# A change to a kernel

A Trainium2 kernel in raw Bass. Each change is traced through the code before it is run; then its result is given, and at the end why.

## The inputs

From the reference program:

~~~python
D_MODEL = 1024
BATCH = 1
SEQ = 512
DEPTH = 1
HGRN_HEADS = 4
HGRN_HEAD_DIM = 128
HGRN_WIDTH = HGRN_HEADS * HGRN_HEAD_DIM
HGRN_CHUNK = 64
FOX_HEADS = 8
FOX_HEAD_DIM = 64
FOX_WIDTH = FOX_HEADS * FOX_HEAD_DIM
FOX_QBLOCK = 128
PEER_HEADS = 8
PEER_DK = 256
PEER_DK_HALF = PEER_DK // 2
N_KEYS = 128
N_EXPERTS = N_KEYS * N_KEYS
PEER_TOPK = 16
PEER_CHUNK = 128
RMS_EPS = 1e-6
_IN_SIZES = (HGRN_WIDTH, HGRN_WIDTH, HGRN_WIDTH, HGRN_WIDTH,
             FOX_WIDTH, FOX_WIDTH, FOX_WIDTH, FOX_HEADS,
             D_MODEL, D_MODEL)
IN_WIDTH = sum(_IN_SIZES)
IN_SPLITS = tuple(int(v) for v in np.cumsum(_IN_SIZES)[:-1])
kernel_name = "hgrn2_fox_gated_peer_block"
_drawn_inputs = setup_inputs
def setup_inputs(seed: int = 0) -> dict:
    key = jax.random.key(seed)
    ks = jax.random.split(key, 16)
    f32 = jnp.float32
    nrm = lambda k, shape, s: jax.random.normal(k, shape, f32) * s
    return {
        "x": nrm(ks[0], (BATCH, SEQ, D_MODEL), 1.0),
        "norm_mix_w": 1.0 + nrm(ks[1], (DEPTH, D_MODEL), 0.02),
        "w_in": nrm(ks[2], (DEPTH, D_MODEL, IN_WIDTH), D_MODEL ** -0.5),
        "hgrn_lb_logits": nrm(ks[3], (DEPTH + 1, HGRN_WIDTH), 0.5),
        "hgrn_norm_w": 1.0 + nrm(ks[4], (DEPTH, HGRN_WIDTH), 0.02),
        "fox_f_bias": 2.0 + nrm(ks[5], (DEPTH, FOX_HEADS), 0.5),
        "w_branch_hgrn": nrm(ks[6], (DEPTH, HGRN_WIDTH, D_MODEL), HGRN_WIDTH ** -0.5),
        "w_branch_fox": nrm(ks[7], (DEPTH, FOX_WIDTH, D_MODEL), FOX_WIDTH ** -0.5),
        "w_out": nrm(ks[8], (DEPTH, D_MODEL, D_MODEL), D_MODEL ** -0.5),
        "norm_ffn_w": 1.0 + nrm(ks[9], (DEPTH, D_MODEL), 0.02),
        "peer_w_q": nrm(ks[10], (DEPTH, D_MODEL, PEER_HEADS * PEER_DK), D_MODEL ** -0.5),
        "peer_sub_keys": nrm(ks[11], (DEPTH, PEER_HEADS, 2, N_KEYS, PEER_DK_HALF), PEER_DK_HALF ** -0.5),
        "peer_u": nrm(ks[12], (DEPTH, N_EXPERTS, D_MODEL), D_MODEL ** -0.5),
        "peer_v": nrm(ks[13], (DEPTH, N_EXPERTS, D_MODEL), 0.5),
        "norm_final_w": 1.0 + nrm(ks[14], (D_MODEL,), 0.02),
    }
def setup_inputs(seed=0):
    import zlib
    import numpy as np
    out = dict(_drawn_inputs(seed))
    spreads = {}
    factors = {'hgrn_norm_w': 3.012, 'norm_final_w': 2.874}
    for name, (base, spread) in spreads.items():
        noise = np.random.default_rng([zlib.crc32(name.encode()), seed]).standard_normal(out[name].shape)
        drawn = base * np.exp(spread * noise) if base else spread * noise
        out[name] = __import__('jax').numpy.asarray(drawn.astype(out[name].dtype))
    for name, factor in factors.items():
        out[name] = (out[name] * factor).astype(out[name].dtype)
    return out
~~~

## The kernel

This version passes the check below. Parts that the changes do not touch are left out, as marked.

~~~python
import concourse.bass as bass
from concourse import mybir
from contextlib import ExitStack
F32 = mybir.dt.float32
F32R = mybir.dt.float32r
BF16 = mybir.dt.bfloat16
U32 = mybir.dt.uint32
ALU = mybir.AluOpType
ACT = mybir.ActivationFunctionType
AX = mybir.AxisListType
P = 128
D = 1024
T = 512
KD = D // P
NT = T // P
# ... lines 16 to 18 left out
PH = 8
NK = 128
NC = NK
TOPK = 16
EPS = 1e-6
W = KD * P
LOWEST = -3.0e38
RAW, SPL, RING = 4, 8, 4
LEAD = 4
# ... lines 28 to 42 left out
WO0 = BR0 + KD
WQ0 = WO0 + KD
NQ = PH * 2
U0 = WQ0 + NQ
V0 = U0 + NC
# ... lines 48 to 50 left out
EV_OFFX, EV_OFFY, EV_DIAG, EV_OUT, EV = 2, 3, 9, 10, 11
# ... lines 52 to 64 left out
TB = 32
QUAD = 4
TS = 3
DT = T - P
S0 = TS * P
# ... lines 70 to 76 stand in the diff
LAST = 2
KEPT = 8
# ... lines 79 to 102 left out
def build(nc, xT, w_in, w_ff, c_head, norm_mix, lb_logits, hgrn_norm, fox_bias, w_a, w_b, w_out, norm_ffn, w_q, keys,
          u_t, u_rows, v_tab, norm_final, c_f32, c_mask, c_iota, y):
# ... lines 105 to 111 stand in the diff
    def sem(name):
        return outer.enter_context(nc.semaphore(name))
    with outer:
        raw = sb(outer, "raw", [P, RAW, W])
# ... lines 116 to 121 left out
        bank = [outer.enter_context(nc.psum_tensor(f"bank{i}", [P, T], F32)) for i in range(6)]
# ... lines 123 to 126 left out
        def spl(n, part, cols):
            s = spl_slot(n)
            return spl_a[:, part, s, cols] if s < RING else spl_b[:, part, s - RING, cols]
# ... lines 130 to 135 stand in the diff
            if n < BR0:
                return w_in[:, COLS[n]:COLS[n] + P].rearrange("(k p) c -> p k c", p=P)
            if n < WO0:
# ... lines 139 to 145 left out
            if n < V0:
                return u_t[n - U0, :, :]
# ... lines 148 to 154 stand in the diff
                dst = raw[:, s, :].rearrange("p (k c) -> p k c", k=KD)
                sp.dma_start(dst[:, 0:4, :], w_a[:, c:c + P].rearrange("(k p) c -> p k c", p=P)) \
# ... lines 157 to 162 left out
            else:
                sp.dma_start(raw[:, s, :], unit_source(n)).then_inc(unit_loaded[s], 16)
# ... lines 165 to 168 left out
        def split_hi(eng, n):
            s = n % RAW
            eng.wait_ge(unit_loaded[s], 16 * loads_before(n, s))
            if spl_before(n) is not None:
                eng.wait_ge(unit_used, last_step(spl_before(n)) + 1)
            eng.activation(spl(n, 0, slice(0, W)), raw[:, s, :], ACT.Copy).then_inc(hi_done, 1)
        def split_lo(eng, n):
            eng.wait_ge(hi_done, n + 1)
            eng.tensor_tensor(spl(n, 1, slice(0, W)), raw[:, n % RAW, :],
                              spl(n, 0, slice(0, W)).bitcast(F32), ALU.subtract).then_inc(lo_done, 1)
# ... lines 179 to 190 left out
        ctx = ExitStack()
        with ctx:
# ... lines 193 to 282 left out
            def gpsimd_mixers(pool):
# ... lines 284 to 287 left out
                pool.wait_ge(lo_done, 2)
# ... lines 289 to 300 left out
                for n in range(N_IN):
                    split_lo(pool, n + LEAD)
                    if n == FF0 + 1:
# ... lines 304 to 307 left out
                        pool.tensor_tensor(ff[:, 1, :], ff[:, 1, :], negc[:, :], ALU.add).then_inc(ff_abs, 1)
# ... lines 309 to 312 left out
                    if n == FF0 + 5:
                        pool.wait_ge(lo_done, n + LEAD + 1)
# ... lines 315 to 366 left out
            def hgrn_exp(act_e, e):
                if e >= EV * HH:
                    return
                h, kind = divmod(e, EV)
# ... lines 371 to 390 left out
            def scalar_mixers(act_e):
# ... lines 392 to 395 left out
                for k in range(KD):
# ... lines 397 to 399 left out
                    if k == 1:
# ... lines 401 to 404 left out
                        act_e.activation(spl(0, 0, half_cols[1]), raw[:, 0, half_cols[1]], ACT.Copy) \
                            .then_inc(hi_done, 1)
# ... lines 407 to 420 left out
                for n in range(N_IN):
                    if n >= EARLY and unit_of_step(n) is not None:
                        split_hi(act_e, unit_of_step(n))
                    p, part = divmod(n - FX_STEP0, 3)
# ... lines 425 to 472 left out
            def vector_mixers(dve):
# ... lines 474 to 478 left out
                for k in range(KD):
# ... lines 480 to 483 left out
                    if k == 1:
                        dve.wait_ge(first_hi, 1)
                        dve.tensor_tensor(spl(0, 1, half_cols[0]), raw[:, 0, half_cols[0]],
                                          spl(0, 0, half_cols[0]).bitcast(F32), ALU.subtract).then_inc(first_lo, 1)
# ... lines 488 to 512 left out
                def pre1(e):
# ... lines 514 to 523 left out
                    dve.tensor_tensor(o[:, :, 0, :], mid, c[:, :, 0, :], ALU.subtract).then_inc(hg_diff, 1)
# ... lines 525 to 549 left out
                def post(e):
                    h, kind = divmod(e, EV)
# ... lines 552 to 583 left out
                for n in range(N_IN):
                    pr = pbank(n)
                    if n - 3 in ON_STEP:
                        h = ON_STEP.index(n - 3)
                        dve.wait_ge(on_mm, h + 1)
                        dve.tensor_scalar(cum[:, h, :], mean_bank(h), 1.0 / P, EPS,
                                          ALU.mult, ALU.add).then_inc(on_mean, 1)
# ... lines 591 to 598 left out
                    if n == N_IN - 1:
                        for k in range(KD):
                            dve.wait_ge(ab_hi, k + 1)
                            dve.tensor_tensor(abs_[:, 1, k, :], ab[:, k, :], abs_[:, 0, k, :].bitcast(F32),
                                              ALU.subtract).then_inc(ab_lo, 1)
# ... lines 604 to 629 left out
                    if HF0 < n <= HQ0:
                        f = n - 1
                        dve.wait_ge(f_sig, f + 1)
                        dve.tensor_scalar(cum[:, f, :], kk[:, f, :], lbt[:, 5, f:f + 1], lbt[:, 4, f:f + 1],
                                          ALU.mult, ALU.add).then_inc(f_ready, 1)
# ... lines 635 to 657 left out
                    if n == FF0 + 5:
                        dve.wait_ge(ff_log, 1)
                        dve.tensor_tensor_scan(negc[:, :], ff[:, 1, :], ff[:, 0, :], 0.0,
                                               ALU.mult, ALU.subtract).then_inc(ff_scan, 1)
# ... lines 662 to 666 left out
                    p, part = divmod(n - FX_STEP0, 3)
# ... lines 668 to 686 left out
            def tensor_mixers(pe):
                def project(n):
                    if n:
                        pe.wait_ge(lo_done, last_step(n) + 1)
# ... lines 691 to 693 left out
                    if HI0 <= n < FF0:
                        i, s0 = n % 4, (n & ~3) % SPL
                        t = slice(i * P, (i + 1) * P)
                        half = spl_a if s0 < RING else spl_b
# ... lines 698 to 701 left out
                    elif n == 0:
                        for k in range(KD):
# ... lines 704 to 706 left out
                            if k == 4:
                                pe.wait_ge(lo_done, 1)
# ... lines 709 to 720 left out
                def hgrn_mm(e):
                    h, kind = divmod(e, EV)
# ... lines 723 to 806 left out
                for n in range(N_IN):
# ... lines 808 to 820 left out
                    p, part = divmod(n - FX_STEP0, 3)
# ... lines 822 to 834 left out
        ctx = ExitStack()
        with ctx:
            abs_ = sb(ctx, "ab_split", [P, 2, KD, T], F32R)
            gate = sb(ctx, "gate", [P, 2, 2, T])
            part = sb(ctx, "part", [P, 2, T])
            mbuf = sb(ctx, "mbuf", [P, 2, T])
            xbuf = sb(ctx, "xbuf", [P, 2, T])
            sqb = sb(ctx, "sqb", [P, 2, T])
            nb = sb(ctx, "nb", [P, 2, T])
# ... lines 844 to 849 stand in the diff
            sg_ready, br_free, m_ready, m_hi, m_lo = (sem("sg_ready"), sem("br_free"), sem("m_ready"),
                                                      sem("m_hi"), sem("m_lo"))
            mchain = sem("mchain")
            h_ready, h_sq, h_sum, h_ms, h_mean, h_root = sem("h_ready"), sem("h_sq"), sem("h_sum"), sem("h_ms"), \
# ... lines 854 to 862 left out
            def sync_queries(sp):
                def gates(c):
# ... lines 865 to 875 left out
                for n in range(BR0, U0):
# ... lines 877 to 884 left out
                    if 0 <= c < KD - 2:
                        sp.wait_ge(h_ready, c + 1)
# ... lines 887 to 890 left out
                store_scores(sp, NQ - 2)
                store_scores(sp, NQ - 1)
# ... lines 893 to 898 stand in the diff
                    act_e.wait_ge(row_done, k + 1 if k < HH else HH)
                    if k >= HH:
                        act_e.wait_ge(fx_out, k - HH + 1)
                    act_e.activation(abs_[:, 0, k, :], ab[:, k, :], ACT.Copy).then_inc(ab_hi, 1)
                for n in range(BR0, U0):
# ... lines 904 to 911 left out
                    elif n < WQ0:
                        c = n - WO0
                        act_e.wait_ge(h_ready, c + 1)
# ... lines 915 to 921 left out
                        act_e.wait_ge(hw_ready, c + 1)
# ... lines 923 to 934 stand in the diff
                    dve.wait_ge(unit_used, BR0 + c + 1)
                    for b in range(2):
                        ins = dve.tensor_tensor(part[:, b, :], bank[2 * ((c + 1) % 2) + b][:, :], gate[:, c % 2, b, :],
# ... lines 938 to 943 left out
                    dve.tensor_tensor(act[:, 1, c, :], mbuf[:, c % 2, :], act[:, 0, c, :].bitcast(F32),
                                      ALU.subtract).then_inc(m_lo, 1)
                for c in range(KD):
                    dve.wait_ge(xres_in[c % 2], 16 * (c // 2 + 1))
                    dve.wait_ge(unit_used, WO0 + c + 1)
                    dve.tensor_tensor(ab[:, c, :], bank[4 + c % 2][:, :], xbuf[:, c % 2, :], ALU.add) \
                        .then_inc(h_ready, 1)
                    dve.wait_ge(h_ready, c + 1)
# ... lines 952 to 962 left out
                    dve.tensor_tensor(abs_[:, 1, c, :], mbuf[:, c % 2, :], abs_[:, 0, c, :].bitcast(F32),
                                      ALU.subtract).then_inc(hw_lo, 1)
                dve.wait_ge(h_ms, 1)
                dve.tensor_scalar(nb[:, 0, :], bank[6][:, :], 1.0 / D, EPS, ALU.mult, ALU.add).then_inc(h_mean, 1)
# ... lines 967 to 976 left out
                for j in range(NQ):
# ... lines 978 to 982 left out
                    if j < KD:
# ... lines 984 to 990 left out
                        dve.tensor_tensor(act[:, 1, j, :], mbuf[:, j % 2, :], act[:, 0, j, :].bitcast(F32),
                                          ALU.subtract).then_inc(x2_lo, 1)
# ... lines 993 to 995 left out
            def tensor_queries(pe):
                for c in range(KD):
                    n = BR0 + c
                    pe.wait_ge(lo_done, n + 1)
# ... lines 1000 to 1011 left out
                for c in range(KD):
                    n = WO0 + c
                    pe.wait_ge(lo_done, n + 1)
                    if c >= 2:
                        pe.wait_ge(h_ready, c - 1)
# ... lines 1017 to 1033 left out
                for j in range(NQ):
                    n = WQ0 + j
                    pe.wait_ge(lo_done, n + 1)
# ... lines 1037 to 1047 left out
                pe.wait_ge(lo_done, U0 + 1)
                pe.wait_ge(x2_lo, KD)
                pe.wait_ge(qt_ready, NQ - 1)
                unit_product(bank[0][:, 0:DT], U0, act, cols=slice(0, DT)).then_inc(unit_used, 1)
# ... lines 1052 to 1075 left out
        gates_in = mixbuf[:, 0:8 * DT].rearrange("p (s b c t) -> p s b c t", s=2, c=4, t=TB)
# ... lines 1077 to 1081 left out
        g_row = sb(outer, "g_row", [P, SLOTS])
        a_row = sb(outer, "a_row", [P, SLOTS])
        v_rows = v_tab.rearrange("a b d -> (a b) d")
        mix_in = [sem("mix_in0"), sem("mix_in1")]
        gelu_stored = [sem(f"gelu_stored{i}") for i in range(4)]
        expert_ready = sem("expert_ready")
        row_in = [sem(f"row_in{i}") for i in range(ROWS)]
        row_used = sem("row_used")
# ... lines 1090 to 1096 stand in the diff
            half, c = part_no % 2, expert_chunk(4 * part_no)
            for s in range(4):
                sp.wait_ge(gelu_stored[s], 16 * (c // 4 + 1))
            sp.dma_start(gelu_in[:, half, :, :], gelu_d[c:c + 4, :, :].rearrange("c p t -> p c t")) \
                .then_inc(mix_in[half], 16)
        def gather(pool, g):
            if g < SLOTS:
                pool.wait_ge(expert_ready, g // (2 * TOPK) + 1)
# ... lines 1105 to 1107 left out
            pool.indirect_dma_start(out=rows[:, g % ROWS, :], out_offset=None,
                                    in_=u_rows[:, :] if g < SLOTS else v_rows,
                                    in_offset=bass.IndirectOffsetOnAxis(ap=expert[:, s:s + 1], axis=0)) \
                .then_inc(row_in[g % ROWS], 16)
        def u_dot(dve, g, x):
            row = rows[:, g % ROWS, :]
# ... lines 1114 to 1116 left out
        ctx = ExitStack()
        with ctx:
# ... lines 1119 to 1124 left out
            top_i = sb(ctx, "top_i", [P, 2, 2, TOPK], U32)
            pair_v = sb(ctx, "pair_v", [P, 2, PH, TOPK])
            pair_i = sb(ctx, "pair_i", [P, 2, TOPK], U32)
# ... lines 1128 to 1135 stand in the diff
            hot_words = hot[:, :, :, :, :].rearrange("p q s t k -> p (q s t k)")
            acc = hot_words[:, 0:2 * D].rearrange("p (h d) -> p h d", h=2)
# ... lines 1138 to 1140 left out
            iota_in = sem("iota_in")
            sc_loaded = [sem(f"sc_loaded{i}") for i in range(PAIRS)]
            heads_read = sem("heads_read")
            z_free = sem("z_free")
# ... lines 1145 to 1150 stand in the diff
            def small(at):
                return bank[3][:, at:at + 4 * TOPK]
            iota = bank[3][:, 0:P]
            rank = small(P).bitcast(U32).rearrange("p (a s k) -> p a s k", a=2, s=2)
            key_f = small(P + 4 * TOPK).rearrange("p (a s k) -> p a s k", a=2, s=2)
            top_v0 = bank[3][:, P + 8 * TOPK:P + 10 * TOPK].rearrange("p (a k) -> p a k", a=2)
            gsum = bank[3][:, P + 10 * TOPK:P + 10 * TOPK + 2 * PH].rearrange("p (s h) -> p s h", s=2)
# ... lines 1158 to 1180 stand in the diff
                sem("row_sum"), sem("f_sq"), sem("f_bias"), sem("f_root"), sem("f_inv"), sem("f_wide"),
                sem("f_out"), sem("stored"))
# ... lines 1183 to 1188 left out
            def _(sp):
                def scores(m):
                    if m >= PAIRS:
                        sp.wait_ge(heads_read, m - PAIRS + 1)
                    sp.dma_start(scb[:, m % PAIRS, :, :, :].rearrange("p h s k -> p (h s) k"),
                                 scores_d[TILES[m // 4], :, 4 * (m % 4):4 * (m % 4) + 4, :]) \
                        .then_inc(sc_loaded[m % PAIRS], 16)
# ... lines 1196 to 1202 stand in the diff
                    for m in range(PAIRS, 16):
# ... lines 1204 to 1211 stand in the diff
                    if U0 + LOAD_LEAD + j < N_UNITS:
                        load_unit(sp, U0 + LOAD_LEAD + j)
                    if j == FINAL_W_AT:
                        sp.wait_ge(tk_slots, NT)
# ... lines 1216 to 1223 left out
                for i in range(TS):
                    for half in range(2):
# ... lines 1226 to 1229 left out
                        sp.dma_start(y[i * P:(i + 1) * P, half * T:(half + 1) * T],
                                     rows[:, i, half * T:(half + 1) * T]).then_inc(stored, 16)
# ... lines 1232 to 1242 stand in the diff
            def _(act_e):
                def weight_hi(j):
                    act_e.wait_ge(a_mult, j + 1)
                    if j >= AWS:
                        act_e.wait_ge(unit_used, V0 + j - AWS + 1)
                    act_e.activation(aws[:, 0, j % AWS, :], aw[:, j % 2, :], ACT.Copy).then_inc(a_hi, 1)
                for j in range(NC):
                    n = U0 + j
                    split_hi(act_e, n + LEAD)
                    act_e.wait_ge(unit_used, n + 1)
# ... lines 1253 to 1259 stand in the diff
                    act_e.activation(z, bank[j % 2][:, 0:DT], ACT.Gelu).then_inc(z_free, 1)
                    for q in range(NQUAD):
                        if QUAD_AT[q] != j:
# ... lines 1263 to 1265 left out
                        if at == 0 and b >= 2:
                            act_e.wait_ge(stage_stored[b % 2], 16 * (b // 2))
# ... lines 1268 to 1270 left out
                        if at == TB - QUAD:
                            act_e.wait_ge(quad_out, q + 1)
                            act_e.dma_start(dense_d[b, :, :], stage[:, b % 2, :, :].rearrange("p c t -> p (c t)")) \
                                .then_inc(stage_stored[b % 2], 16)
# ... lines 1275 to 1290 left out
                    if j == NC - 3:
                        act_e.wait_ge(row_used, SLOTS)
# ... lines 1293 to 1307 left out
                for i in range(TS):
                    for half in range(2):
                        act_e.wait_ge(bank_final, 2 * i + half + 1)
                        act_e.activation(square[:, half, :], out_bank[i][half][:, :], ACT.Square,
                                         accum_out=fin[:, i, half:half + 1]).then_inc(f_sq, 1)
# ... lines 1313 to 1320 left out
            def _(dve):
                count = [0]
                made = [0, 0]
                def mark(ins):
                    count[0] += 1
                    ins.then_inc(tchain, 1)
                def settle(hold=False):
                    dve.wait_ge(tchain, count[0])
                    if hold:
                        dve.nop(nofuse=True)
                def dots(n):
                    for g in range(made[0], made[0] + n):
                        u_dot(dve, g, x_rows[:, :, :].rearrange("p b t -> p (b t)"))
                    made[0] += n
                def quads(n):
                    for q in range(made[1], made[1] + n):
                        if q >= HOTS:
                            dve.wait_ge(quad_done, q - HOTS + 1)
                        cols = slice(q * QUAD, (q + 1) * QUAD)
                        dve.tensor_tensor(hot[:, q % HOTS, :, :, :],
                                          iota.unsqueeze(1).unsqueeze(1).to_broadcast([P, 2, QUAD, NK]),
# ... lines 1342 to 1352 stand in the diff
                    rest = [knock[:, l * n:(l + 1) * n] for l in range(len(lists))]
                    for values, index, src in lists:
# ... lines 1355 to 1373 left out
                def retrieve_pair(i, p):
# ... lines 1375 to 1395 left out
                    settle()
                    mark(dve.tensor_copy(rank_f[:, :, :, :], rank[:, :, :, :]))
# ... lines 1398 to 1404 stand in the diff
                                           .unsqueeze(3).to_broadcast([P, 4, TOPK, TOPK]),
                                           ranks, ALU.is_equal))
# ... lines 1407 to 1424 left out
                                    expert_f[:, :, :].rearrange("p h k -> p (h k)")).then_inc(expert_ready, 1)
                def shift(i):
# ... lines 1427 to 1432 stand in the diff
                    mark(dve.tensor_reduce(gsum[:, 0, :], e, AX.X, ALU.add))
# ... lines 1434 to 1454 stand in the diff
                        dve.wait_ge(a_lo, j - 1)
                    dve.tensor_tensor(aw[:, j % 2, :].rearrange("p (b t) -> p b t", t=TB),
                                      gelu_in[:, half, j % 4, :].rearrange("p (b t) -> p b t", t=TB),
                                      gates_in[:, half, :, j % 4, :], ALU.mult).then_inc(a_mult, 1)
                def weight_lo(j):
                    dve.wait_ge(a_hi, j + 1)
                    dve.tensor_tensor(aws[:, 1, j % AWS, :], aw[:, j % 2, :], aws[:, 0, j % AWS, :].bitcast(F32),
                                      ALU.subtract).then_inc(a_lo, 1)
                def add_row(g):
                    s = g - SLOTS
                    row = rows[:, g % ROWS, :]
                    dve.wait_ge(row_in[g % ROWS], 16 * (g // ROWS + 1))
                    if s == 0:
                        dve.wait_ge(row_h, 1)
                        dve.scalar_tensor_tensor(out=acc[:, 0, :], in0=row, scalar=a_row[:, 0:1], in1=row_bank,
                                                 op0=ALU.mult, op1=ALU.add).then_inc(row_used, 1)
                    elif s == 1:
                        dve.tensor_scalar(acc[:, 1, :], row, a_row[:, 1:2], None, ALU.mult).then_inc(row_used, 1)
# ... lines 1473 to 1477 left out
                for i in range(NT):
                    for p in range(PH // 2):
                        if i and p == 1:
                            slots_out(i - 1)
                        retrieve_pair(i, p)
# ... lines 1483 to 1496 stand in the diff
                weight(1)
                weight_lo(0)
                weight_lo(1)
                dve.wait_ge(z_gelu, 1)
# ... lines 1501 to 1507 stand in the diff
                    for s in range(min(SLOTS, j * SLOTS // ROW_STEPS), min(SLOTS, (j + 1) * SLOTS // ROW_STEPS)):
                        add_row(SLOTS + s)
# ... lines 1510 to 1513 left out
                    if j == NC - 4:
                        dve.wait_ge(row_used, 2 * SLOTS)
                        dve.tensor_tensor(acc[:, 0, :], acc[:, 0, :], acc[:, 1, :], ALU.add).then_inc(row_sum, 1)
                    if j == NC - 3:
                        dve.wait_ge(f_sq, 1)
                        dve.tensor_scalar(fin[:, TS, BIAS:BIAS + 1], fin[:, TS, SUM_SQ0:SUM_SQ0 + 1], 1.0 / D, EPS,
                                          ALU.mult, ALU.add).then_inc(f_bias, 1)
# ... lines 1521 to 1527 left out
                for i in range(TS):
# ... lines 1529 to 1532 left out
                    dve.tensor_scalar(fin[:, i, BIAS:BIAS + 1], fin[:, i, SUM_SQ0:SUM_SQ0 + 1], 1.0 / D, EPS,
                                      ALU.mult, ALU.add).then_inc(f_bias, 1)
# ... lines 1535 to 1542 left out
            def _(pe):
# ... lines 1544 to 1549 left out
                def expert_product(j, i):
                    for half in range(2):
                        d = slice(half * T, (half + 1) * T)
                        t = slice(i * P, (i + 1) * P)
                        ins = passes(out_bank[i][half][:, :], aws[:, 0, j % AWS, t], aws[:, 1, j % AWS, t],
                                     spl(V0 + j, 0, d), spl(V0 + j, 1, d), False, j == NC - 1)
                        if j == NC - 1:
# ... lines 1557 to 1568 stand in the diff
                    for q in range(NQUAD):
                        if QUAD_AT[q] != j:
# ... lines 1571 to 1573 left out
                            pe.wait_ge(quad_out, q - 1)
                        for t in range(QUAD):
# ... lines 1576 to 1582 stand in the diff
                                ins = nc.tensor.transpose(bank[2][:, a * P:(a + 1) * P],
                                                          slot[:, i % 2, a, :, :].rearrange("p h k -> p (h k)"), ident)
                            ins.then_inc(tk_tr, 1)
                pe.wait_ge(quad_out, NQUAD)
                residual(out_bank[0], 0, False)
                residual(out_bank[1], 1, False)
                pe.wait_ge(row_used, SLOTS)
                residual([x_rows[:, 0, :], x_rows[:, 1, :]], TS, True).then_inc(row_h, 1)
                for j in range(NC - LAST):
                    expert_ready_for(j)
                    for i in range(TS):
                        if j == 0 and i == 2:
                            pe.wait_ge(z_free, NC)
# ... lines 1596 to 1603 left out
def kernel(x, norm_mix_w, w_in, hgrn_lb_logits, hgrn_norm_w, fox_f_bias, w_branch_hgrn, w_branch_fox,
# ... lines 1605 to 1626 left out
    arrays = {
# ... lines 1628 to 1642 left out
        "u_rows": c(peer_u[0]),
        "v_tab": c(peer_v[0].reshape(NK, NC, D)),
# ... lines 1645 to 1651 stand in the diff
            for n, a in arrays.items()}
    y = nc.dram_tensor("out_y", (T, D), F32, kind="ExternalOutput").ap()
# ... lines 1654 to 1656 left out
~~~

## The check

Each version is built for the chip and then run in the instruction-level simulator with its race detector on. The run must end, and the outputs must be finite and agree with the reference within bounds. A version can fail by a data race, a semaphore race, a deadlock, NaN or inf, wrong values, a read of memory that it has not written, or a refusal by the build. The simulator fills memory that was never written with NaN and refuses most reads of bytes that still belong to an earlier tile. The race detector takes semaphore waits and drains, with what follows from them, as order. Queue order serves between TensorE's matmuls and transposes, except in the row-tile case below; on another engine it does not order a compute instruction's write after an earlier compute instruction's read, whatever the distance. It also counts as data races, when nothing orders them, two engines on one PSUM bank and 32-partition quadrant, reads included; two matmuls from different row tiles of one tiling mode into one bank and quadrant; and two Pool instructions in which different Q7 cores both read or both write the same 16 partitions, the cores being counted from each operand's start partition. A wait on an engine's compute instruction covers its earlier compute instructions. Most reads of SBUF or PSUM bytes last written under another tensor's name are refused, padding included.

## Change 1, to the kernel above

~~~diff
--- before.py
+++ after.py
@@ -70,7 +70,13 @@
 TILES = [3, 0, 1, 2]
 SLOTS = PH * TOPK
 ROWS = 6
-NQUAD = DT // QUAD
+PLACED = 1
+DB = (DT - P) // TB
+NQUAD = (DT - P) // QUAD
+VEC_PIECE = [66, 68, 70, 73, 75, 78, 80, 83, 87, 90, 93, 95, 98, 100, 102, 105, 108, 110, 111, 114, 116, 118, 120,
+             123, 125, 127, 128, 129]
+VEC_UNIT = [44, 46, 48, 50, 52, 54, 56, 58, 62, 64, 66, 68, 70, 72, 74, 76, 78, 80, 82, 84, 86, 88, 90, 92, 94, 96,
+            100, 102]
 HOTS = 4
 PAIRS = 3
 AWS = 3
@@ -105,7 +111,9 @@
     gates_d = nc.dram_tensor("gates_raw", (16, P, T), F32, kind="Internal").ap()
     scores_d = nc.dram_tensor("key_scores", (NT, P, NQ, NK), F32, kind="Internal").ap()
     gelu_d = nc.dram_tensor("gelu_ux", (NC, P, DT), F32, kind="Internal").ap()
-    dense_d = nc.dram_tensor("dense_gates", (DT // TB, P, NC * TB), F32, kind="Internal").ap()
+    dense_d = nc.dram_tensor("dense_gates", (DB, P, NC * TB), F32, kind="Internal").ap()
+    placed_d = nc.dram_tensor("placed_gates", (P * NC * P, 1), F32, kind="Internal").ap()
+    placed_rows = placed_d.rearrange("(p x) o -> p (x o)", p=P)
     outer = ExitStack()
     def sb(ctx, name, shape, dt=F32):
         return ctx.enter_context(nc.sbuf_tensor(name, shape, dt))
@@ -130,6 +138,12 @@
         unit_loaded = [sem(f"unit_loaded{i}") for i in range(RAW)]
         ab_hi, ab_lo = sem("ab_hi"), sem("ab_lo")
         hi_done, lo_done, unit_used = sem("hi_done"), sem("lo_done"), sem("unit_used")
+        vec_lo, placed_zero = sem("vec_lo"), sem("placed_zero")
+        def wait_lo(eng, n):
+            if n - U0 in VEC_UNIT:
+                eng.wait_ge(vec_lo, VEC_UNIT.index(n - U0) + 1)
+            else:
+                eng.wait_ge(lo_done, n + 1 - sum(m < n - U0 for m in VEC_UNIT))
         def unit_source(n):
             if n == FF0:
                 return w_ff.rearrange("(k p) c -> p k c", p=P)
@@ -148,7 +162,7 @@
             return v_tab[:, expert_chunk(n - V0), :]
         def load_unit(sp, n):
             if n >= RAW:
-                sp.wait_ge(lo_done, n - RAW + 1)
+                wait_lo(sp, n - RAW)
             s = n % RAW
             if BR0 <= n < WO0:
                 c = (n - BR0) * P
@@ -844,6 +858,8 @@
             scs = sb(ctx, "scs", [P, 2, NT, NK])
             key_t = sb(ctx, "key_t", [P, NQ, NK])
             qt = sb(ctx, "qt", [P, 2, T])
+            blank = sb(ctx, "blank", [P, 2 * P])
+            blank_ready = sem("blank_ready")
             keys_in = sem("keys_in")
             gate_in = [sem("gate_in0"), sem("gate_in1")]
             xres_in = [sem("xres_in0"), sem("xres_in1")]
@@ -893,6 +909,9 @@
             def gpsimd_queries(pool):
                 for n in range(BR0, U0):
                     split_lo(pool, n + LEAD)
+                    if n == WO0:
+                        pool.wait_ge(h_ready, 1)
+                        pool.memset(blank[:, :], 0.0).then_inc(blank_ready, 1)
             def scalar_queries(act_e):
                 for k in range(KD):
                     act_e.wait_ge(g_done, k + 1 if k < HH else HH)
@@ -923,12 +942,19 @@
                         act_e.activation(abs_[:, 0, c, :], mbuf[:, c % 2, :], ACT.Copy).then_inc(hw_hi, 1)
                     else:
                         k = n - WQ0
+                        if k < 4:
+                            act_e.wait_ge(blank_ready, 1)
+                            part = placed_rows[:, k * NC * P // 4:(k + 1) * NC * P // 4]
+                            act_e.dma_start(part.rearrange("p (r x) -> p r x", x=2 * P),
+                                            blank[:, :].unsqueeze(1).to_broadcast([P, NC // 8, 2 * P])) \
+                                .then_inc(placed_zero, 16)
                         if k == 0:
                             act_e.wait_ge(h_mean, 1)
                             act_e.activation(nb[:, 1, :], nb[:, 0, :], ACT.Sqrt).then_inc(h_root, 1)
                         if k < KD:
                             act_e.wait_ge(x2_ready, k + 1)
                             act_e.activation(act[:, 0, k, :], mbuf[:, k % 2, :], ACT.Copy).then_inc(x2_hi, 1)
+                act_e.wait_ge(placed_zero, 64)
             def vector_queries(dve):
                 for c in range(KD):
                     dve.wait_ge(sg_ready, c + 1)
@@ -1090,7 +1116,9 @@
         z_gelu, a_ready = sem("z_gelu"), sem("a_ready")
         def mix_gates(sp, part_no):
             half, c = part_no % 2, expert_chunk(4 * part_no)
-            sp.dma_start(gates_in[:, half, :, :, :].rearrange("p b c t -> p b (c t)"),
+            sp.dma_start(gates_in[:, half, 0:4, :, :].rearrange("p b c t -> p (b c t)"),
+                         placed_rows[:, c * P:(c + 4) * P]).then_inc(mix_in[half], 16)
+            sp.dma_start(gates_in[:, half, 4:, :, :].rearrange("p b c t -> p b (c t)"),
                          dense_d[:, :, c * TB:(c + 4) * TB].rearrange("b p x -> p b x")) \
                 .then_inc(mix_in[half], 16)
         def mix_gelu(sp, part_no):
@@ -1128,8 +1156,10 @@
             rank_f = sb(ctx, "rank_f", [P, 2, 2, TOPK])
             slot = sb(ctx, "slot", [P, 2, 3, PH, TOPK])
             expert_f = sb(ctx, "expert_f", [P, 2, TOPK])
-            slot_t = sb(ctx, "slot_t", [P, 3, DT])
-            iota_f = sb(ctx, "iota_f", [P, P])
+            slot_t = sb(ctx, "slot_t", [P, 3, DT - P])
+            place = sb(ctx, "place", [P, SLOTS], U32)
+            place_g = sb(ctx, "place_g", [P, SLOTS])
+            iota_f = sb(ctx, "iota_f", [P, 2, P])
             scb = sb(ctx, "scb", [P, PAIRS, 2, 2, NK])
             aw = scb[:, :, :, :, :].rearrange("p m h s k -> p (m h s k)")[:, 0:2 * DT].rearrange("p (j t) -> p j t", j=2)
             hot = sb(ctx, "hot", [P, HOTS, 2, QUAD, NK])
@@ -1145,6 +1175,7 @@
             tk_shift, tk_exp, tk_slots, tk_tr = sem("tk_shift"), sem("tk_exp"), sem("tk_slots"), sem("tk_tr")
             tchain = sem("tchain")
             hot_ready, hotg_ready = sem("hot_ready"), sem("hotg_ready")
+            placed_in = sem("placed_in")
             quad_done = sem("quad_done")
             quad_out = sem("quad_out")
             stage_stored = [sem("stage_stored0"), sem("stage_stored1")]
@@ -1158,23 +1189,28 @@
             GATES_MIX_AT = [119, 122]
             FINAL_W_AT = 96
             SCORES_AT = [0, 0, 0, 8, 14, 19, 24, 30, 35, 41, 46, 52, 58, 64, 70, 76]
-            EXP_AT = [20, 41, 63, 85]
-            SLOTS_AT = [None, 43, 65, 91]
-            GATHER_AT = [6, 6, 6, 7, 7, 7, 8, 11, 12, 13, 14, 15, 16, 17, 18, 20, 21, 22, 22, 23, 25, 26, 27, 27,
-                         28, 29, 30, 31, 32, 33, 33, 34, 35, 36, 37, 38, 39, 39, 40, 41, 42, 43, 44, 45, 46, 47,
-                         49, 50, 51, 52, 54, 55, 56, 57, 59, 60, 61, 63, 64, 65, 66, 68, 69, 71, 72, 73, 75, 76,
-                         77, 79, 80, 81, 83, 84, 90, 90, 91, 91, 92, 92, 93, 94, 94, 95, 95, 96, 96, 97, 97, 98,
-                         98, 99, 99, 100, 100, 101, 101, 102, 102, 103, 103, 104, 104, 105, 105, 106, 106, 107,
-                         107, 108, 108, 109, 109, 110, 110, 111, 111, 112, 112, 113, 113, 114, 114, 115, 115, 116,
-                         116, 117]
-            PAIR_DOTS = [0, 2, 4, 4, 6, 6, 6, 6, 6, 4, 4, 4, 4, 4, 4, 4]
-            PAIR_QUADS = [0, 0, 0, 0, 0, 0, 0, 0, 0, 8, 8, 8, 8, 8, 8, 8]
+            EXP_AT = [18, 39, 66, 94]
+            SLOTS_AT = [None, None, 68, 97]
+            GATHER_AT = [3, 3, 3, 4, 4, 4, 5, 8, 9, 10, 11, 12, 13, 14, 15, 17, 18, 19, 20, 21, 22, 23, 24, 24, 25,
+                         26, 27, 28, 29, 29, 30, 31, 32, 33, 34, 35, 35, 36, 37, 38, 40, 41, 42, 43, 45, 46, 47,
+                         48, 49, 50, 51, 52, 54, 54, 55, 56, 57, 59, 60, 61, 61, 63, 64, 65, 66, 67, 68, 69, 71,
+                         72, 74, 75, 76, 78, 80, 81, 83, 84, 85, 87, 88, 90, 90, 92, 94, 96, 96, 97, 97, 98, 98,
+                         99, 99, 100, 101, 101, 102, 102, 104, 104, 105, 105, 106, 107, 107, 108, 109, 109, 110,
+                         111, 111, 112, 112, 113, 114, 114, 115, 115, 116, 116, 117, 117, 118, 118, 119, 119, 120,
+                         120]
+            PUT_AT = [41, 41, 42, 42, 42, 43, 44, 44, 44, 44, 45, 46, 46, 46, 47, 48, 49, 49, 50, 50, 50, 51, 52,
+                      52, 52, 53, 53, 54, 54, 55, 56, 58, 59, 59, 60, 60, 60, 62, 62, 62, 62, 63, 64, 64, 64, 65,
+                      66, 66, 67, 67, 68, 68, 68, 69, 70, 70, 70, 70, 71, 72, 72, 72, 73, 73, 74, 74, 74, 75, 75,
+                      76, 76, 76, 77, 77, 77, 78, 78, 78, 78, 79, 80, 80, 80, 80, 80, 80, 81, 82, 82, 82, 82, 82,
+                      82, 83, 84, 84, 85, 85, 86, 86, 86, 86, 86, 87, 88, 88, 88, 88, 88, 89, 89, 89, 90, 90, 90,
+                      91, 91, 92, 92, 92, 92, 92, 93, 93, 94, 94, 96, 96]
+            PAIR_DOTS = [0, 2, 4, 4, 6, 6, 6, 6, 6, 6, 6, 6, 6, 5, 5, 5]
+            PAIR_QUADS = [0, 0, 0, 0, 0, 0, 0, 0, 0, 0, 0, 0, 0, 8, 10, 10]
             PIECES = 8
-            QUAD_AT = [49, 50, 50, 51, 52, 52, 53, 54, 54, 55, 56, 56, 57, 57, 58, 59, 59, 60, 61, 61, 62, 62, 63,
-                       64, 65, 65, 66, 67, 67, 68, 69, 69, 70, 71, 71, 72, 72, 73, 74, 75, 75, 76, 77, 77, 78, 78,
-                       79, 80, 80, 81, 82, 83, 83, 84, 85, 86, 86, 87, 88, 89, 89, 90, 91, 91, 94, 94, 95, 95, 96,
-                       96, 97, 97, 99, 99, 100, 100, 101, 102, 102, 103, 104, 104, 105, 105, 107, 107, 108, 108,
-                       109, 109, 110, 110, 112, 112, 113, 113]
+            QUAD_AT = [74, 76, 76, 77, 78, 79, 80, 81, 82, 83, 83, 84, 84, 85, 86, 87, 88, 88, 89, 90, 90, 91, 91,
+                       92, 93, 94, 95, 95, 96, 96, 97, 97, 99, 100, 100, 101, 101, 102, 103, 103, 104, 104, 105,
+                       105, 106, 106, 107, 108, 108, 109, 109, 110, 110, 111, 111, 112, 113, 113, 114, 114, 115,
+                       115, 116, 116]
             a_mult, a_hi, a_lo = sem("a_mult"), sem("a_hi"), sem("a_lo")
             bank_final, row_h, final_in = sem("bank_final"), sem("row_h"), sem("final_in")
             row_sum, f_sq, f_bias, f_root, f_inv, f_wide, f_out, stored = (
@@ -1196,7 +1232,7 @@
                 for s in range(2):
                     sp.wait_ge(sc_stored[s], 16 * (NQ // 2))
                 scores(0)
-                sp.dma_start(iota_f[:, :], c_iota).then_inc(iota_in, 16)
+                sp.dma_start(iota_f[:, :, :].rearrange("p a k -> p (a k)"), c_iota).then_inc(iota_in, 16)
                 for m in range(1, PAIRS):
                     scores(m)
                 for j in range(2 * NC):
@@ -1204,8 +1240,9 @@
                         if SCORES_AT[m] == j:
                             scores(m)
                     if j == GATES_MIX_AT[0]:
+                        sp.wait_ge(placed_in, 16 * SLOTS)
                         for half in range(2):
-                            sp.wait_ge(stage_stored[half], 16 * (DT // TB // 2))
+                            sp.wait_ge(stage_stored[half], 16 * (DB // 2))
                     for part_no in range(2):
                         if GATES_MIX_AT[part_no] == j:
                             mix_gates(sp, part_no)
@@ -1232,11 +1269,25 @@
                 sp.wait_ge(stored, 16 * (2 * TS + 1))
             @block.gpsimd
             def _(pool):
+                def put(k):
+                    if k == 0:
+                        pool.wait_ge(tk_slots, PLACED + 1)
+                        pool.wait_ge(placed_zero, 64)
+                    elif k % TOPK == 0:
+                        pool.wait_ge(placed_in, 16 * k)
+                    pool.indirect_dma_start(out=placed_d[:, :],
+                                            out_offset=bass.IndirectOffsetOnAxis(ap=place[:, k:k + 1], axis=0),
+                                            in_=place_g[:, k:k + 1], in_offset=None, compute_op=ALU.add) \
+                        .then_inc(placed_in, 16)
                 for j in range(NC):
-                    split_lo(pool, U0 + LEAD + j)
+                    if LEAD + j not in VEC_UNIT:
+                        split_lo(pool, U0 + LEAD + j)
                     for g in range(len(GATHER_AT)):
                         if GATHER_AT[g] == j:
                             gather(pool, g)
+                    for k in range(SLOTS):
+                        if PUT_AT[k] == j:
+                            put(k)
                 for g in range(len(GATHER_AT), 2 * SLOTS):
                     gather(pool, g)
             @block.scalar
@@ -1253,7 +1304,7 @@
                     kept = j >= NC - KEPT
                     if j == NC - KEPT:
                         for half in range(2):
-                            act_e.wait_ge(stage_stored[half], 16 * (DT // TB // 2))
+                            act_e.wait_ge(stage_stored[half], 16 * (DB // 2))
                     if j >= 4 and not kept:
                         act_e.wait_ge(gelu_stored[j % 4], 16 * (j // 4))
                     z = gelu_in[:, j // 4 % 2, j % 4, :] if kept else gl[:, j % 4, :]
@@ -1342,11 +1393,18 @@
                                           slot_t[:, 0:2, cols].unsqueeze(3).to_broadcast([P, 2, QUAD, NK]),
                                           ALU.is_equal).then_inc(hot_ready, 1)
                     made[1] += n
+                def low_part(piece):
+                    if piece in VEC_PIECE:
+                        n = U0 + VEC_UNIT[VEC_PIECE.index(piece)]
+                        dve.wait_ge(hi_done, n + 1)
+                        dve.tensor_tensor(spl(n, 1, slice(0, W)), raw[:, n % RAW, :],
+                                          spl(n, 0, slice(0, W)).bitcast(F32), ALU.subtract).then_inc(vec_lo, 1)
                 def fill(m, x):
                     def share(n):
                         return n * (x + 1) // PIECES - n * x // PIECES
                     if m % 4 == 0 and m and x == 2:
                         normalise(m // 4 - 1)
+                    low_part(PIECES * m + x)
                     quads(share(PAIR_QUADS[m]))
                     dots(share(PAIR_DOTS[m]))
                 def top16(lists, n, m, x):
@@ -1398,7 +1456,7 @@
                     settle()
                     if m == 0:
                         dve.wait_ge(iota_in, 16)
-                        mark(dve.tensor_copy(iota, iota_f[:, :]))
+                        mark(dve.tensor_copy(iota, iota_f[:, 0, :]))
                         settle()
                     mark(dve.tensor_tensor(pick[:, :, :, :],
                                            rank_f[:, :, :, :].rearrange("p a s k -> p (a s) k")
@@ -1427,6 +1485,25 @@
                     dve.tensor_tensor(slot[:, i % 2, 2, :, :], pair_v[:, i % 2, :, :],
                                       pair_v[:, i % 2, :, 0:1].to_broadcast([P, PH, TOPK]), ALU.subtract) \
                         .then_inc(tk_shift, 1)
+                def place_index():
+                    row = slot[:, PLACED % 2, 0, :, :].rearrange("p h k -> p (h k)")
+                    chunk = slot[:, PLACED % 2, 1, :, :].rearrange("p h k -> p (h k)")
+                    mark(dve.tensor_copy(place[:, :], chunk))
+                    settle()
+                    mark(dve.tensor_scalar(place[:, :], place[:, :], 3, None, ALU.bitwise_and))
+                    settle()
+                    mark(dve.tensor_copy(place_g[:, :], place[:, :]))
+                    mark(dve.scalar_tensor_tensor(out=row, in0=row, scalar=float(NC * P), in1=iota_f[:, 1, :],
+                                                  op0=ALU.mult, op1=ALU.add))
+                    settle()
+                    mark(dve.scalar_tensor_tensor(out=row, in0=chunk, scalar=float(P), in1=row,
+                                                  op0=ALU.mult, op1=ALU.add))
+                    settle()
+                    mark(dve.scalar_tensor_tensor(out=row, in0=place_g[:, :], scalar=float(TB - P), in1=row,
+                                                  op0=ALU.mult, op1=ALU.add))
+                    settle()
+                    mark(dve.tensor_copy(place[:, :], row))
+                    settle()
                 def normalise(i):
                     e = slot[:, i % 2, 2, :, :]
                     dve.wait_ge(tk_exp, i + 1)
@@ -1434,21 +1511,24 @@
                     settle()
                     mark(dve.reciprocal(gsum[:, 1, :], gsum[:, 0, :]))
                     settle()
-                    gates = e if i else g_row[:, :].rearrange("p (h k) -> p h k", h=PH)
+                    if i == PLACED:
+                        place_index()
+                    flat = {0: g_row, PLACED: place_g}
+                    gates = flat[i][:, :].rearrange("p (h k) -> p h k", h=PH) if i in flat else e
                     dve.tensor_tensor(gates, e, gsum[:, 1, :].unsqueeze(2).to_broadcast([P, PH, TOPK]), ALU.mult) \
                         .then_inc(tk_slots, 1)
                 def slots_out(i):
-                    if i == 0:
+                    if i <= PLACED:
                         return
-                    dve.wait_ge(tk_tr, i)
-                    cols = slice(TILES[i] * P, (TILES[i] + 1) * P)
+                    dve.wait_ge(tk_tr, i - PLACED)
+                    cols = slice((i - PLACED - 1) * P, (i - PLACED) * P)
                     mark(dve.tensor_copy(slot_t[:, :, cols],
                                          bank[2][:, 0:3 * P].rearrange("p (a t) -> p a t", a=3)))
                     settle()
                 def weight(j):
                     half = j // 4 % 2
                     if j % 4 == 0:
-                        dve.wait_ge(mix_in[half], 16 + 32 * (j // 8))
+                        dve.wait_ge(mix_in[half], 32 + 48 * (j // 8))
                     if j < KEPT:
                         dve.wait_ge(z_free, NC - KEPT + j + 1)
                     if j >= 2:
@@ -1483,14 +1563,15 @@
                         if i == 0:
                             expert_rows(p)
                     shift(i)
-                quads(8)
+                quads(4)
                 dots(4)
                 normalise(NT - 1)
                 dots(2)
                 slots_out(NT - 1)
-                for step in range(16):
-                    quads(2)
-                    dots(2 + step % 2)
+                for step in range(11):
+                    low_part(PIECES * NT * PH // 2 + step)
+                    quads(min(3, NQUAD - made[1]))
+                    dots(min(2 + step % 2, SLOTS - made[0]))
                 dots(SLOTS - made[0])
                 assert made == [SLOTS, NQUAD], made
                 weight(0)
@@ -1501,7 +1582,7 @@
                 dve.tensor_tensor(a_row[:, :], a_row[:, :], g_row[:, :], ALU.mult) \
                     .then_inc(a_ready, 1)
                 dve.wait_ge(a_ready, 1)
-                dve.wait_ge(lo_done, V0 + LEAD)
+                wait_lo(dve, V0 + LEAD - 1)
                 for j in range(NC):
                     if j + 2 < NC:
                         weight(j + 2)
@@ -1557,12 +1638,12 @@
                             ins.then_inc(bank_final, 1)
                     return ins
                 def expert_ready_for(j):
-                    pe.wait_ge(lo_done, V0 + j + 1)
+                    wait_lo(pe, V0 + j)
                     pe.wait_ge(a_lo, j + 1)
                 for j in range(NC):
                     n = U0 + j
                     if j >= 1:
-                        pe.wait_ge(lo_done, n + 1)
+                        wait_lo(pe, n)
                         if j >= 2:
                             pe.wait_ge(z_free, j - 1)
                         unit_product(bank[j % 2][:, 0:DT], n, act, cols=slice(0, DT)).then_inc(unit_used, 1)
@@ -1576,7 +1657,7 @@
                             ins = nc.tensor.matmul(bank[4 + q % 2][:, t * P:(t + 1) * P], hot[:, q % HOTS, 0, t, :],
                                                    hot[:, q % HOTS, 1, t, :], start=True, stop=True)
                         ins.then_inc(quad_done, 1)
-                    for i in range(1, NT):
+                    for i in range(PLACED + 1, NT):
                         if SLOTS_AT[i] == j:
                             pe.wait_ge(tk_slots, i + 1)
                             for a in range(3):
@@ -1645,7 +1726,9 @@
         "norm_final": c(np.broadcast_to(norm_final_w, (P, D))),
         "c_f32": c_f32.astype(np.float32),
         "c_mask": c(np.stack(masks, axis=1).reshape(P, 8 * P).astype(np.float32)),
-        "c_iota": c(np.broadcast_to(np.arange(P, dtype=np.float32), (P, P))),
+        "c_iota": c(np.concatenate([np.broadcast_to(np.arange(P, dtype=np.float32), (P, P)),
+                                    np.broadcast_to((t[0] // TB * P + t[0] % TB).astype(np.float32)[:, None], (P, P))],
+                                   axis=1)),
     }
     nc = bacc.Bacc("TRN2", target_bir_lowering=False, num_devices=1)
     args = {n: nc.dram_tensor("in_" + n, a.shape, mybir.dt.from_np(a.dtype), kind="ExternalInput").ap()
~~~

### Trace

**Step 1, inventory.**
- Constants: `NQUAD` 96→64, `DB`=8, `PLACED`=1, `VEC_PIECE`, `VEC_UNIT`.
- DRAM: `dense_d` shrinks to 8 blocks; `placed_d` (2097152,1) and its view `placed_rows` [128,16384] are new.
- `vec_lo`, `placed_zero`, `wait_lo`; `load_unit` waits through `wait_lo`.
- Query phase: `blank` [P,256], `blank_ready`, a Pool memset, four ACT DMAs, a final ACT wait for 64.
- `mix_gates` becomes two DMAs; `weight` waits 32+48k.
- `slot_t` is narrowed; `place`, `place_g` and a two-plane `iota_f` appear; `placed_in` is new.
- The schedules are new: `EXP_AT`, `SLOTS_AT`, `GATHER_AT`, `PUT_AT`, `PAIR_*`, `QUAD_AT`.
- SP waits for puts and stages; Pool skips vector units and issues `put`.
- DVE gains `low_part`, `place_index`, new `normalise`/`slots_out` and an 11-step tail.
- PE uses `wait_lo` and transposes only i=2,3; `c_iota` is [P,256].

**Step 2, semaphore arithmetic.** `VEC_UNIT` and `VEC_PIECE` each hold 28 entries. Pool increments `lo_done` once per remaining unit, in order. Unit 45 waits for U0+46-1, which matches one skipped unit (44). Unit V0+3 waits for V0+4-28. Before U0 the sum is 0. The DVE reaches `wait_lo(dve, V0 + LEAD - 1)` before its final phase. For a vector unit, `vec_lo` index+1 is right because pieces are issued in ascending order. A raw slot reload for unit n waits on the low part of n-4, which itself waited `hi_done`, so both readers are done. The spl slot is protected by `split_hi`'s `unit_used` wait.

**Step 3, can `low_part` deadlock?** Unit u needs ACT at the start of j=u-4, hence j≤u-5 complete. First: piece 66 (m=8), unit 44, ACT j=40. Exp 1 at j=39 needs `shift(1)`, after m=7. Middle: piece 95, unit 68, ACT j=64, below exp 2 at 66. Last in the pairs: piece 127, unit 96, ACT j=92, below exp 3 at 94, which needs `shift(3)`. Tail pieces 128 and 129 take units 100 and 102, needing ACT 96 and 98. `slots_out(3)` before them needs PE j=97; units 97, 98 and 99 are Pool's and 96 is already done. Whether `fill` is called with all x of 0..7 is in omitted lines; its shares presuppose it.

**Step 4, quads.** `QUAD_AT` has 64 entries; q needs q-4 finished. Quads 0..7 are made at pieces 104..111: q4 at 108 needs PE j=74, whose unit 74 was split at piece 102. q5 needs j=76, split at 105. In m=14, q12 at piece 115 needs q8 at j=82, unit 82 split at 111. In m=15, q20 at 122 needs j=88, split at 118; q27 at 127 needs q23 at j=92, split at 123. q28..31 need j=93..95, with unit 94 split at 125. The first 32 quads read tile i=2; q30 and q31 at j=97 precede the transpose and are already made. In the tail, q32..34 need j=96,96,97; q37 needs q33 at j=100, whose unit was split one step earlier. Counts: 28+4+3·10+2=64. The quad chain is feasible.

**Step 5, dots, gathers and scores.** `GATHER_AT` has 128 entries. Dot g=57 at piece 95 needs Pool j=59, so unit 58 (piece 83). g=78 at 127 needs j=85, units ≤84 (114) and quads ≤84, made. g=84 before `slots_out(3)` needs j=94, unit 94 split at 125 and q25 made. On Pool, the gather of j=89 or less reaches g=80, while exp 3 is awaited with 83 dots made. Tail: PE j=103 needs Pool j=99, gathers ≤90, and 92 dots are made by then. Dots total 79+4+2+27=112, then 16 more. The exact ring wait and `LOAD_LEAD` are omitted. With loads seven ahead, the last score load (j=76) needs unit 78, and vector unit 78 is split at piece 108, before pair 15.

**Step 6, does Pool's `put` block anything?** `PUT_AT` counts 128. The first, at j=41, waits `tk_slots` 2, set by `normalise(1)` at piece 66 x=2, before `low_part(66)`. That needs only ACT j=39. Later waits concern puts already issued. SP waits for 16·128 at 119, after the last put at 96.

**Step 7, address formula.** Wanted by `gates_in[:, half, 0:4]`: p·16384 + (c//4)·512 + b·128 + (c%4)·32 + t. Computed: row·16384 + (b·128+t) + c·128 − 96(c&3), and c·128−96(c%4) = (c//4)·512+(c%4)·32. The same. Values stay under 2^24, exact in fp32. The intermediate `place_g` holds c&3 before being overwritten by gates, and each dependent op has a `settle()`. `slot` plane 0 is row and plane 1 chunk, agreeing with the one-hot matmul's stationary/moving order. `t` in the host expression is defined in omitted lines; `t[0]` has to be the token index.

**Step 8, scatter-add.** Within one DMA the token term makes addresses unique. Two heads may select the same expert for one token, and the Trainium skill's "DMA: Bandwidth & Descriptors" warns that accumulates in flight on the same bytes lose updates. Each head is 16 puts, experts inside a head are distinct, and `elif k % TOPK == 0: pool.wait_ge(placed_in, 16 * k)` separates heads. Accumulation is issued from Pool, the engine that page requires. How precisely the detector follows indirect destinations is not shown.

**Step 9, is `placed_d` initialised?** Each quarter is 4096 columns, 16 repeats of 256; four cover 16384. Put 0 waits 64. The memset precedes through `blank_ready`. `blank` may overlay mixer bytes; `h_ready` 1 follows PE's use of WO0 and the DVE's earlier work. ACT waits 64 before its query work ends, protecting `blank` from reuse. `part` becomes local in `scalar_queries`; its printed uses follow the assignment, while some lines are omitted.

**Step 10, consumers.** Each gates part now adds 32 and gelu 16: 32, then 80, as `32 + 48 * (j // 8)`. Dense blocks 0..7 carry tiles 1 and 2 and land in b 4..11. `stage_stored` waits use 8//2=4 each. `slots_out(2)` waits `tk_tr` 1 from PE j=68 (unit 68 at piece 95, before m=13); `slots_out(3)` waits 2. The bank 2 rewrite at j=97 follows `tk_slots` 4, issued after the settled copy of tile i=2.

**Step 11, slot reuse.** `normalise(1)` reads `slot[:, 1]`, and `shift(3)` rewrites it. Queue order alone would not cover this, but later `settle()` waits are on later DVE instructions and include the read. Puts read `place` and `place_g`, which nothing rewrites. SBUF growth is 1 KiB in queries and about zero in experts; the total cannot be formed.

**Step 12, weighing.** No fault follows from the printed lines. The riskiest new access is the accumulating scatter to `placed_d`, closed by the wait at every sixteenth put and `placed_zero` at 64. Remaining doubt lies in how the detector treats puts in flight together and in hidden lines. The forecast is a pass.

Verdict before the run: it passes the check (chance of passing: 77 in 100).

### Result

The version passed the check. It also gave the right result on a Trainium2 chip.

## Why change 1 passed

A near version read memory that it had not written, or went out of bounds:

~~~text
RuntimeError: Attempt to read data for sbuf tensor slot_t (id: 61) accessed memory that's potentially conflicting with
  - xbuf (line 119, 
~~~

From that version to this one (the hunks that bear on the fault; one other is left out):

~~~diff
--- before.py
+++ after.py
@@ -1191,25 +1191,25 @@
             SCORES_AT = [0, 0, 0, 8, 14, 19, 24, 30, 35, 41, 46, 52, 58, 64, 70, 76]
             EXP_AT = [18, 39, 66, 94]
-            SLOTS_AT = [None, None, 68, 99]
+            SLOTS_AT = [None, None, 68, 97]
             GATHER_AT = [3, 3, 3, 4, 4, 4, 5, 8, 9, 10, 11, 12, 13, 14, 15, 17, 18, 19, 20, 21, 22, 23, 24, 24, 25,
                          26, 27, 28, 29, 29, 30, 31, 32, 33, 34, 35, 35, 36, 37, 38, 40, 41, 42, 43, 45, 46, 47,
                          48, 49, 50, 51, 52, 54, 54, 55, 56, 57, 59, 60, 61, 61, 63, 64, 65, 66, 67, 68, 69, 71,
-                         72, 74, 75, 77, 79, 81, 82, 84, 86, 88, 90, 92, 94, 98, 98, 99, 99, 100, 100, 101, 101,
-                         102, 102, 103, 103, 104, 104, 105, 105, 106, 106, 107, 107, 108, 108, 109, 109, 110, 110,
-                         111, 111, 112, 112, 113, 113, 114, 114, 115, 115, 116, 116, 117, 117, 118, 118, 119, 119,
-                         120, 120]
-            PUT_AT = [41, 42, 42, 42, 43, 44, 44, 44, 44, 45, 46, 46, 46, 47, 48, 48, 49, 50, 50, 50, 51, 52, 52,
-                      52, 53, 53, 54, 54, 55, 57, 58, 58, 59, 60, 60, 60, 62, 62, 62, 62, 63, 64, 64, 64, 65, 66,
-                      66, 66, 67, 68, 68, 68, 69, 70, 70, 70, 70, 71, 72, 72, 72, 73, 73, 74, 75, 76, 77, 78, 78,
-                      78, 78, 78, 79, 80, 80, 80, 80, 81, 82, 82, 83, 83, 84, 84, 84, 84, 85, 86, 86, 86, 86, 86,
-                      87, 87, 88, 88, 89, 89, 90, 90, 90, 90, 91, 92, 92, 92, 92, 92, 94, 98, 98, 98, 100, 100,
-                      100, 102, 102, 102, 104, 104, 104, 106, 106, 118, 118, 118, 118, 118]
-            PAIR_DOTS = [0, 2, 4, 4, 6, 6, 6, 6, 6, 6, 6, 6, 6, 4, 4, 4]
-            PAIR_QUADS = [0, 0, 0, 0, 0, 0, 0, 0, 0, 0, 0, 0, 0, 8, 12, 12]
+                         72, 74, 75, 76, 78, 80, 81, 83, 84, 85, 87, 88, 90, 90, 92, 94, 96, 96, 97, 97, 98, 98,
+                         99, 99, 100, 101, 101, 102, 102, 104, 104, 105, 105, 106, 107, 107, 108, 109, 109, 110,
+                         111, 111, 112, 112, 113, 114, 114, 115, 115, 116, 116, 117, 117, 118, 118, 119, 119, 120,
+                         120]
+            PUT_AT = [41, 41, 42, 42, 42, 43, 44, 44, 44, 44, 45, 46, 46, 46, 47, 48, 49, 49, 50, 50, 50, 51, 52,
+                      52, 52, 53, 53, 54, 54, 55, 56, 58, 59, 59, 60, 60, 60, 62, 62, 62, 62, 63, 64, 64, 64, 65,
+                      66, 66, 67, 67, 68, 68, 68, 69, 70, 70, 70, 70, 71, 72, 72, 72, 73, 73, 74, 74, 74, 75, 75,
+                      76, 76, 76, 77, 77, 77, 78, 78, 78, 78, 79, 80, 80, 80, 80, 80, 80, 81, 82, 82, 82, 82, 82,
+                      82, 83, 84, 84, 85, 85, 86, 86, 86, 86, 86, 87, 88, 88, 88, 88, 88, 89, 89, 89, 90, 90, 90,
+                      91, 91, 92, 92, 92, 92, 92, 93, 93, 94, 94, 96, 96]
+            PAIR_DOTS = [0, 2, 4, 4, 6, 6, 6, 6, 6, 6, 6, 6, 6, 5, 5, 5]
+            PAIR_QUADS = [0, 0, 0, 0, 0, 0, 0, 0, 0, 0, 0, 0, 0, 8, 10, 10]
             PIECES = 8
-            QUAD_AT = [74, 76, 76, 77, 78, 78, 80, 80, 81, 82, 82, 83, 84, 84, 85, 85, 86, 87, 88, 88, 89, 90, 90,
-                       91, 91, 92, 92, 93, 93, 94, 95, 95, 96, 96, 97, 97, 98, 98, 99, 99, 101, 102, 103, 103, 104,
-                       104, 105, 105, 106, 106, 107, 107, 109, 109, 110, 111, 111, 112, 112, 113, 114, 114, 115,
-                       115]
+            QUAD_AT = [74, 76, 76, 77, 78, 79, 80, 81, 82, 83, 83, 84, 84, 85, 86, 87, 88, 88, 89, 90, 90, 91, 91,
+                       92, 93, 94, 95, 95, 96, 96, 97, 97, 99, 100, 100, 101, 101, 102, 103, 103, 104, 104, 105,
+                       105, 106, 106, 107, 108, 108, 109, 109, 110, 110, 111, 111, 112, 113, 113, 114, 114, 115,
+                       115, 116, 116]
             a_mult, a_hi, a_lo = sem("a_mult"), sem("a_hi"), sem("a_lo")
             bank_final, row_h, final_in = sem("bank_final"), sem("row_h"), sem("final_in")
@@ -1564,12 +1564,12 @@
                             expert_rows(p)
                     shift(i)
-                quads(8)
+                quads(4)
                 dots(4)
                 normalise(NT - 1)
                 dots(2)
                 slots_out(NT - 1)
-                for step in range(12):
+                for step in range(11):
                     low_part(PIECES * NT * PH // 2 + step)
-                    quads(2)
+                    quads(min(3, NQUAD - made[1]))
                     dots(min(2 + step % 2, SLOTS - made[0]))
                 dots(SLOTS - made[0])
~~~

`slot_t` now has 2·128 columns. Before `slots_out(NT - 1)` only columns 0 to 127 are written, by `slots_out(2)`, and at `QUAD = 4` they feed quads 0 to 31. The DVE therefore may make at most 32 quads before that call. `PAIR_QUADS` gives 8+10+10 = 28 and `quads(4)` makes it exactly 32. Quad 32, the first to read column 128, comes in the tail after the copy and its `settle()`.

The near version had 8+12+12 = 32 in the pairs and then `quads(8)`. Quads 32 to 39 would read columns 128 to 159 before any write under the name `slot_t`. The message names a read of `slot_t` over bytes of `xbuf`, a query-phase buffer. That fits; that quad 32 was the instruction refused is likely, since the message prints no columns. The deciding rule is the check's own: most reads of bytes last written under another tensor's name are refused.

The scatter rests on a different rule, from the skill page on DMA: accumulates in flight on the same bytes can lose updates. Addresses inside one put differ by token, and `pool.wait_ge(placed_in, 16 * k)` at every sixteenth put separates the heads.

The trace in hindsight. The forecast was right. Step 4 decided it: 28+4 quads before `slots_out(NT - 1)`, and "The first 32 quads read tile i=2". Step 12 nevertheless named the scatter as riskiest, not this exact limit.

Recounted, 64 quads, 128 puts, 112 dots followed by 16, and 32 then 80 for `mix_in` all hold.

Steps 3, 5, 7, 9 and 12 lean on left-out lines: the `fill` calls, the gather ring wait and `LOAD_LEAD`, the host's `t`, later uses of the local `part`, and hidden code. The passing run settles these for the simulator, including how it treats puts in flight together. The correct chip result shows no sign of a lost addition in that run.

To carry over. When a table is filled in parts and its readers are moved by a schedule, sum the readers issued before each fill and compare them with the columns written so far. Here 32 quads are allowed before the second copy into `slot_t`, and a 33rd reads unwritten bytes.
